# A change to a kernel

A Trainium2 kernel in raw Bass. Each change is traced through the code before it is run; then its result is given, and at the end why.

## The inputs

From the reference program:

~~~python
D_MODEL = 1024
BATCH = 1
SEQ = 512
DEPTH = 2
PLE_DIM = 256
Q_BLOCK = 128
RNN_WIDTH = 512
RNN_BLOCKS = 8
CONV_WIDTH = 4
LRU_C = 8.0
DSA_HEADS = 8
DSA_HEAD_DIM = 64
IDX_HEADS = 4
IDX_DIM = 64
DSA_TOPK_MAX = 256
MLA_HEADS = 16
MLA_Q_LORA = 512
MLA_KV_LORA = 256
MLA_NOPE = 64
MLA_ROPE = 32
MLA_V = 64
ROPE_BASE = 10000.0
D_FF = 4 * D_MODEL
DN_ALPHA = (2 * DEPTH) ** 0.25
DN_BETA = (8 * DEPTH) ** -0.25
LN_EPS = 1e-5
RMS_EPS = 1e-6
N_EVEN = (DEPTH + 1) // 2
N_ODD = DEPTH // 2
EVEN_SPLITS = (RNN_WIDTH, RNN_WIDTH, DSA_HEADS * DSA_HEAD_DIM, DSA_HEAD_DIM, DSA_HEAD_DIM,
               IDX_HEADS * IDX_DIM, IDX_DIM, IDX_HEADS)
EVEN_IN = sum(EVEN_SPLITS)
EVEN_MIX = RNN_WIDTH + DSA_HEADS * DSA_HEAD_DIM
MLA_DOWN = MLA_Q_LORA + MLA_KV_LORA + MLA_ROPE
MLA_MIX = MLA_HEADS * MLA_V
CTX_LEN = 256
GRID_W = 64
BLOCK = 128
WINDOW = 128
EPS = 1e-6
N_MOD = 6
D_FF_2 = 4 * D_MODEL
A_HEADS = 4
A_HEAD_DIM = D_MODEL // 8
A_WIDTH = A_HEADS * A_HEAD_DIM
B_HEADS = 8
def setup_inputs(seed=0):
    out = dict(first_inputs(seed))
    for name, value in second_inputs(seed + 1).items():
        if name != "x":
            out[name + "_2"] = value
    return out
def setup_inputs(seed=0):
    import zlib
    import numpy as np
    out = dict(_drawn_inputs(seed))
    spreads = {}
    factors = {'hy_conv_b': 6.707,
     'hy_ga_b': 8.0,
     'hy_gx_b': 8.0,
     'mla_q_norm': 8.0,
     'mla_kv_norm': 8.0,
     'norm1_g_2': 3.348,
     'mlstm_norm_g_2': 8.0,
     'swa_q_norm_g_2': 8.0,
     'swa_k_norm_g_2': 8.0,
     'swa_sink_2': 8.0,
     'c_q_norm_g_2': 8.0,
     'c_k_norm_g_2': 8.0}
    for name, (base, spread) in spreads.items():
        noise = np.random.default_rng([zlib.crc32(name.encode()), seed]).standard_normal(out[name].shape)
        drawn = base * np.exp(spread * noise) if base else spread * noise
        out[name] = __import__('jax').numpy.asarray(drawn.astype(out[name].dtype))
    for name, factor in factors.items():
        out[name] = (out[name] * factor).astype(out[name].dtype)
    return out
~~~

## The kernel

This version passes the check below. Parts that the changes do not touch are left out, as marked.

~~~python
from contextlib import ExitStack
import concourse.bass as bass
from concourse import mybir
F32 = mybir.dt.float32
F32R = mybir.dt.float32r
ALU = mybir.AluOpType
ACT = mybir.ActivationFunctionType
AX = mybir.AxisListType
P = 128
D = 1024
KD = D // P
LAT, CTX = 512, 256
TOK = LAT + CTX
LT, CT = LAT // P, CTX // P
# ... lines 15 to 28 left out
FF = 4 * D
# ... lines 30 to 36 left out
CONST_SIZES = [("ident", P), ("mean", P), ("mean128", P), ("mean64", P), ("rot64", P), ("rot128", P), ("after", P), ("before", P),
# ... lines 38 to 60 left out
PLAN_A = [("hy_xr", 4), ("hy_yr", 4), ("hy_q", 4), ("hy_ki", 4), ("hy_v", 1), ("hy_gate", 8), ("idx", 6),
# ... lines 62 to 64 left out
          ("mla", 4 * MLA_H), ("mla_out", 8), ("ln_v2", 1), ("ple_g1", 8), ("ple_p1", 8),
# ... lines 66 to 68 left out
          ("rms2", 1), ("c_k", 2), ("c_v", 2), ("c_q", 8), ("c_n", 20), ("cat", LT * C_H), ("c_out", 8),
          ("mlp3", GROUPS * (GH + KD))]
PLAN_B = [("load", 17), ("dsa", 4 * DSA_H), ("dsa_o", 4), ("mla", 4 * MLA_H), ("mla_o", 8), ("ka", 6), ("va", 6), ("vb", 2), ("cols", 1),
          ("sw", 8 * B_H), ("sw_o", 8), ("hs", 8),
          ("cat", 2 * LT * C_H), ("cat_o", 8), ("out", 8)]
PLAN_W = [("hy_xr", 4), ("hy_yr", 4), ("hy_q", 4), ("hy_ki", 4), ("hy_out", 8), ("ple_g0", 8), ("mlp0", GROUPS * UNITS),
          ("mla_out", 8), ("ple_g1", 8), ("mlp1", GROUPS * UNITS), ("ab", AB_UNITS), ("ab_out", 8), ("mlp2", GROUPS * UNITS),
          ("c_k", 2), ("c_q", 8), ("c_out", 8), ("mlp3", GROUPS * UNITS)]
PLAN_X = [(n, KD) for n in ("hy", "hy_out", "mlp0", "mla_out", "mlp1", "ab", "ab_out", "mlp2", "cin", "c_out", "mlp3")]
def bases(plan):
    at, base = 0, {}
# ... lines 80 to 84 left out
def build(nc, d, consts, out):
    with ExitStack() as ctx:
# ... lines 87 to 99 left out
        work = sb("work", [P, WORK])
# ... lines 101 to 109 left out
        def area(*shape, at=None):
            if at is not None:
                cursor[0] = at
            n = 1
            for s in shape:
                n *= s
            v = work[:, cursor[0]:cursor[0] + n]
            cursor[0] += n
            assert cursor[0] <= WORK, cursor[0]
            if len(shape) == 2:
                return v.rearrange("p (a b) -> p a b", b=shape[1])
            if len(shape) == 3:
                return v.rearrange("p (a b c) -> p a b c", b=shape[1], c=shape[2])
            if len(shape) == 4:
                return v.rearrange("p (a b c e) -> p a b c e", b=shape[1], c=shape[2], e=shape[3])
            return v
        def split(name, shape, at):
            return nc.alloc_sbuf_tensor_at(name, shape, F32R, offset=WORK_AT + 4 * at)
        xn = area(LT, D, at=0)
        cn, pn, rows = area(CT, D, at=20764), area(2, LT, 256), area(2, P)
# ... lines 130 to 138 left out
        sH, sL = ({n: split(f"{h}{n}", [P, KD, n], (1 + e) * KD * n) for n in (LAT, TOK)}
                  for e, h in enumerate(("act_hi", "act_lo")))
# ... lines 141 to 143 left out
        wH, wL = (split(h, [P, 2, KD * P], SPLIT_W + e * 2 * KD * P) for e, h in enumerate(("w_hi", "w_lo")))
        MC = N_MOD * D // GROUPS
# ... lines 146 to 149 left out
        kT, iqT, ikT, vN, iw = area(LAT), area(2, LAT), area(LAT), area(LT, DSA_D), area(LT, IDX_H)
        gr, gi, t2, mixT0 = area(RC, LAT), area(RC, LAT), area(RC, LAT), area(KD, LAT)
        isc, relu, pens = area(LT, LAT), area(2, 2, LAT), area(4, LAT)
# ... lines 153 to 157 left out
        qf, kf, vM = area(MLA_H, LAT, at=0), area(MLA_H, LAT), area(LT, MLA_H * MLA_V)
        cqT, ckvT, sq1, rs1 = area(4, LAT), area(2, LAT), area(4, LAT), area(2, LAT)
        rt, krt = area(2, LAT), area(2, LAT)
        on1 = area(LT, D, at=2 * MLA_H * LAT + LT * D)
        prob1, turn1 = area(2, LAT), area(2, LAT)
        mixT1 = area(KD, LAT, at=0)
# ... lines 164 to 175 left out
        hs = area(6, A_H, P, at=late)
        R0, R1, R2, R3 = area(2, TOK, at=0), area(2, TOK), area(2, TOK), area(2, TOK)
        sqb, rsb, rtb = area(4, TOK, at=0), area(2, TOK), area(2, LAT)
        Cn = area(2, A_H, P + 1, at=0)
        lw = area(2, 4, P + 1)
        peak = const[:, CONST["cosM"][0]:CONST["dist"][1]].rearrange("p (a b) -> p a b", a=2)
        vaT = [peak[:, h, :] for h in range(2)] + [pT.rearrange("p a b c -> p (a b c)")[:, TOK * h:TOK * h + TOK] for h in range(2)]
        vbT = [pT.rearrange("p a b c -> p (a b c)")[:, 2 * TOK:2 * TOK + LAT], sb("vb_ctx", [P, CTX])[:, :]]
        row_out = [R3, R0, gF, R1]
        on2c = area(CT, 512, at=2 * (2 * A_H * (P + 1)))
        prob2, turn2 = area(2, 640), area(2, 640)
        assert cursor[0] <= KD * TOK
        on2 = pT.rearrange("p a b c -> p (a b) c")
        mixT3 = area(KD, LAT, at=0)
        qC, vC, kC = area(KD, LAT, at=3 * KD * TOK), area(6, 256, at=4 * KD * TOK), area(C_KV, TOK, at=0)
        sqc, rsc, rtc = area(4, TOK), area(2, TOK), area(2, LAT)
        prob3, turn3, on3 = area(2, TOK), area(2, TOK), area(LT, D)
        ident_in, const_in, rows_in, x_in, c_in, p_in, bias_in = (
            sem(n) for n in ("ident_in", "const_in", "rows_in", "x_in", "c_in", "p_in", "bias_in"))
        gates_in = sem("gates_in")
        ada_landed = [sem(f"ada_landed{i}") for i in range(2)]
        a_ready, a_free = [sem(f"a_ready{i}") for i in range(2)], [sem(f"a_free{i}") for i in range(2)]
        b_ready, b_free = [sem(f"b_ready{i}") for i in range(2)], [sem(f"b_free{i}") for i in range(2)]
        w_landed = [sem(f"w_landed{i}") for i in range(NW)]
        o_ready, o_free = sem("o_ready"), sem("o_free")
        stage_over = sem("stage_over")
        out_set, out_stored = sem("out_set"), sem("out_stored")
        S = {n: sem(n) for n in (
            "centered", "squared", "sum_ready", "sum_read", "mean_read", "norm_set", "acc_zero", "relu_used", "act_hi", "act_split", "w_hi", "w_split", "g_hi", "hidden_set",
            "ada_used", "ada_sum", "row_ready", "row_set", "row_turned", "conv_set", "sqrt_set", "lam_exp", "lam_set",
            "bias_set", "dsa_max", "mla_max", "sw_max", "cat_max", "rope_raw", "root_set", "head_sq",
            "onat_set", "kr_set", "rot_set", "rot_used", "log_set", "pens_set", "row_arg", "exp_arg", "lstm_d",
            "lstm_ready", "lstm_free", "score_set", "kw_set", "state_set", "hs_sq", "residual_set",
# ... lines 209 to 234 left out
        def meet(eng):
            met[eng.engine] = met.get(eng.engine, 0) + 1
            eng.drain().then_inc(stage_over, 1)
            eng.wait_ge(stage_over, 4 * met[eng.engine])
# ... lines 239 to 241 left out
        def chunk(stage, last, *copies):
            slot, pairs = wbuf[:, len(chunks) % NW], []
            for col, src, kt, cols, *pitch in copies:
                if isinstance(cols, int):
                    pairs.append((slot[:, 0:kt, col:col + cols], src))
                else:
                    pitch = pitch[0] if pitch else cols[1]
                    for k in range(kt):
                        dst = slot[:, k, :].rearrange("p (h c) -> p h c", c=pitch)
                        h0, c0 = col // pitch, col % pitch
                        pairs.append((dst[:, h0:h0 + cols[0], c0:c0 + cols[1]], src[:, k]))
# ... lines 253 to 276 left out
        chunk("mla", ("mla_cq", 3), (0, *tile_cols(w, 0, 512)))
        chunk("mla", ("mla_kr", 0), (0, *tile_cols(w, 512, 800)), (288, *tile_cols(w, 784, 800)),
# ... lines 279 to 291 left out
        out_chunks("mla_out", d["mla_w_out"][0])
# ... lines 293 to 313 left out
        out_chunks("c_out", d["c_w_out_2"][0])
# ... lines 315 to 337 left out
        def unit(eng, stage, u, g=0):
            if stage[:3] == "mlp":
# ... lines 340 to 342 left out
                w, a = w.rearrange("p a b -> p (a b)").rearrange("p (k c) -> p k c", c=D), (u - GH) * 256
# ... lines 344 to 371 left out
        def window(qt):
            return list(range(max(qt - 1, 0), min(qt + 2, LT)))
# ... lines 374 to 382 left out
        def swa_masks(qt, h):
            m = []
            for i, b in enumerate(window(qt)):
                if b != qt:
                    m.append((CTX + i * P, CTX + i * P + P, C["after"] if b < qt else C["before"]))
# ... lines 388 to 391 left out
        def swa_v(qt, kb, h):
            t = LT + kb if kb < CT else window(qt)[kb - CT]
            kv = h // (B_H // B_KV)
            return vb[:, t, kv * B_D:kv * B_D + B_D]
        diag = C["before"]
        ATT = {
            "dsa": dict(H=DSA_H, QT=LT, dv=DSA_D, nkb=lambda qt: qt + 1, logits=dsa_logits,
                        masks=lambda qt, h: [],
                        v=lambda qt, kb, h: vN[:, kb, :], prob=prob0, turn=turn0, onat=lambda qt: on0.rearrange("p a b -> p (a b)")[:, qt * 512:qt * 512 + 512], sink=False),
            "mla": dict(H=MLA_H, QT=LT, dv=MLA_V, nkb=lambda qt: qt + 1, logits=mla_logits,
# ... lines 402 to 404 left out
            "sw": dict(H=B_H, QT=6, dv=B_D, nkb=lambda qt: CT + len(window(qt)) if qt < LT else CT,
                       logits=lambda qt, h: swa_logits(qt, h) if qt < LT else swa_logits(qt - LT, h, False),
                       masks=lambda qt, h: swa_masks(qt, h) if qt < LT else [], v=swa_v, prob=prob2, turn=turn2,
                       onat=lambda qt: on2[:, qt, :] if qt < LT else on2c[:, qt - LT, :], sink=True),
            "cat": dict(H=C_H, QT=LT, dv=P, nkb=lambda qt: 6, logits=cat_logits, masks=lambda qt, h: [],
                        v=lambda qt, kb, h: vC[:, kb, (h // 4) * P:(h // 4) * P + P], prob=prob3,
                        turn=turn3, onat=lambda qt: on3[:, qt, :], sink=False),
        }
        n_o = {"dsa": 0, "mla": 4, "sw": 8, "cat": 14}
# ... lines 414 to 435 left out
        def rows_of_queries(name):
            return list(range(ATT[name]["QT"]))[::-1 if name == "mla" else 1]
# ... lines 438 to 467 left out
        def _(sp):
# ... lines 469 to 476 left out
            def small_loads():
# ... lines 478 to 485 left out
                for dst, g in ((bI[:, 0:1], 0), (bI[:, 1:2], 2), (bF[:, 0:1], 1), (bF[:, 1:2], 3)):
                    sp.dma_start(dst, gb[g]).then_inc(bias_in, 16)
# ... lines 488 to 490 left out
            while n < len(chunks):
# ... lines 492 to 494 left out
                if copies is not None:
                    used(n)
                    for dst, src in copies:
                        sp.dma_start(dst, src).then_inc(w_landed[n % NW], 16)
# ... lines 499 to 502 left out
                def group(i, n0, more, first):
# ... lines 504 to 507 left out
                    sp.dma_start(wbuf[:, (n0 + 1) % NW].rearrange("p a b -> p (a b)").rearrange("p (k c) -> p k c", c=D),
                                 w2[part, :].rearrange("(k p) c -> p k c", p=P)).then_inc(w_landed[(n0 + 1) % NW], 16)
                    if stage in ADA:
                        l = ADA[stage]
                        src = d["ada_w_2"][l].rearrange("(e k p) c -> e p k c", p=P, e=2)
                        for e in range(2):
                            if not first:
                                sp.wait_ge(S["ada_used"], 2 * (i - 1) + (2 * GROUPS * l + e + 1))
                            elif e == 0:
                                sp.wait_ge(S["act_split"], BASE_X[("hy_out", "mla_out")[l]] + KD)
# ... lines 518 to 522 left out
            for t in range(LT):
                sp.wait_ge(out_set, t + 1)
                sp.dma_start(out[0][t * P:t * P + P], xn[:, t, :]).then_inc(out_stored, 16)
            sp.wait_ge(out_stored, 16 * LT)
        @block.tensor
        def _(pe):
# ... lines 529 to 559 left out
            def split_products(stage, js, n, operands, more=0, halves=None, wait=None):
# ... lines 561 to 565 left out
                for ks in halves:
                    for j in js:
                        s, _ = A(stage, j)
                        for a, b in ((0, min(n, 512)), (512, n)):
                            if b <= a:
                                continue
                            for k in ks:
                                if wait is not None and j == js[0] and a == 0:
                                    wait(k)
                                w_hi, w_lo, x_hi, x_lo = operands(j, k)
                                first, last = k == halves[0][0], k == halves[-1][-1]
                                pe.matmul(psA[:, s, a:b], w_hi, x_hi[:, a:b], start=first, stop=False)
                                pe.matmul(psA[:, s, a:b], w_hi, x_lo[:, a:b], start=False, stop=False)
# ... lines 579 to 583 left out
            def split_linear(stage, x_hi, x_lo, n, wait=None, units=KD, behind=None):
                for u in range(units):
                    pe.wait_ge(S["w_split"], BASE_W[stage] + u + 1)
                    hi, lo = split_place(wH, stage, u), split_place(wL, stage, u)
                    split_products(stage, [u], n, lambda j, k: (hi[:, k, :], lo[:, k, :], x_hi[:, k, :], x_lo[:, k, :]),
                                   wait=wait if u == 0 else None)
                    if behind and u >= 2:
                        behind(u - 2)
                if behind:
                    behind(units - 2)
                    behind(units - 1)
# ... lines 595 to 610 left out
            def attention(name, beside=None):
                s = ATT[name]
                us = units(name)
                def turn_probs(u, qt, h, b0):
                    emptied(pe, *unit_product(name, u))
                    for g, kbs in enumerate(turned_groups(name, qt)):
                        turn(name, b0 + g, [((kb - kbs[0]) * P, s["prob"][:, u % 2, kb * P:kb * P + P]) for kb in kbs])
                def weigh_values(u, qt, h, b0):
                    for g in range(len(turned_groups(name, qt))):
                        turned(pe, name, b0 + g)
                    n = n_o[name] + rows_of_queries(name).index(qt)
                    if h == 0 and n > 0:
                        pe.wait_ge(o_free, n)
                    nkb = s["nkb"](qt)
                    for kb in range(nkb):
                        ins = pe.matmul(psO[:, h * s["dv"]:(h + 1) * s["dv"]], s["turn"][:, u % 2, kb * P:kb * P + P],
                                        s["v"](qt, kb, h), start=(kb == 0), stop=(kb == nkb - 1))
                    if h == s["H"] - 1:
                        ins.then_inc(o_ready, 1)
                for step in range(len(us) + 2):
                    if beside:
                        beside[0](step)
                    if step < len(us):
                        u, qt, h, _ = us[step]
                        if name == "dsa":
                            pe.wait_ge(S["bias_set"], u + 1)
                        product(*unit_product(name, u), s["logits"](qt, h))
                    if 0 <= step - 1 < len(us):
                        turn_probs(*us[step - 1])
                    if beside:
                        beside[1](step - 1)
                    if step >= 2:
                        weigh_values(*us[step - 2])
                pe.wait_ge(S["onat_set"], n_o[name] + s["QT"])
                width = s["H"] * s["dv"] // P
                if name == "sw":
                    for t in range(width):
                        turn("sw_o", t, [(qt * P, s["onat"](LT + qt)[:, t * P:t * P + P]) for qt in range(CT)])
                for t in range(width):
                    turn(name + "_o", t + (width if name == "sw" else 0),
                         [(qt * P, s["onat"](qt)[:, t * P:t * P + P]) for qt in range(LT)])
# ... lines 652 to 681 left out
            def mlp(name, index, n):
                with pe.Fori(0, GROUPS) as i:
                    more = i * ((GH + KD) // 2)
                    for u in range(GH):
                        pe.wait_ge(S["w_split"], i * UNITS + (BASE_W[name] + u + 1))
                        hi, lo = split_place(wH, name, u), split_place(wL, name, u)
                        split_products(name, [u], n, lambda j, k: (hi[:, k, :], lo[:, k, :], sH[n][:, k, :], sL[n][:, k, :]),
# ... lines 689 to 719 left out
            def ple(l):
                split_linear(f"ple_g{l}", sH[LAT], sL[LAT], LAT, split_here(f"mlp{l}"))
# ... lines 722 to 724 left out
            for k in range(KD):
                turn("load", k, [(t * P, xn[:, t, k * P:k * P + P]) for t in range(LT)])
            meet(pe)
            split_linear("hy_xr", xH, xL, LAT, split_here("hy"), 4)
            split_linear("hy_yr", xH, xL, LAT, None, 4)
            pe.wait_ge(rows_in, ROWS_IN)
            turn("load", 8, [(0, rows[:, 0, :]), (P, rows[:, 1, :])])
            split_linear("hy_q", xH, xL, LAT, None, 4)
            split_linear("hy_ki", xH, xL, LAT, None, 4)
            w = weights(pe, "hy", 4)
            product("hy_v", 0, [tokens(w, 0, 68, xT, t, 68 * t) for t in range(LT)])
# ... lines 736 to 740 left out
            for l in range(2):
                for k in range(2):
                    turn("load", 13 + 2 * l + k, [(t * P, pn[:, l, t, k * P:k * P + P]) for t in range(LT)])
# ... lines 744 to 750 left out
            for qt in range(1, LT):
# ... lines 752 to 757 left out
            attention("dsa")
            meet(pe)
            split_linear("hy_out", sH[LAT], sL[LAT], LAT, split_here("hy_out"), behind=mean_of("hy_out"))
# ... lines 761 to 766 left out
            w = weights(pe, "mla", 0)
# ... lines 768 to 770 left out
            w = weights(pe, "mla", 1)
# ... lines 772 to 782 left out
                    product("uq", 3 * c + m, features(w, m * P, cqT, LAT, 4),
                            wait=(lambda k: pe.wait_ge(S["latent_set"], k + 1)) if c + m == 0 else None)
                product("uq", 3 * c + 2, [(0, LAT, [(w[:, k, 256:384], cqT[:, k, :]) for k in range(4)]),
                                          (512, 512 + LAT, [(w[:, k, 384:512], cqT[:, k, :]) for k in range(4)])])
            pe.wait_ge(S["latent_set"], 6)
            for c in range(4):
                w = weights(pe, "ukv", c)
                for m in range(2):
                    product("ukv", 4 * c + m, features(w, m * P, ckvT, LAT, 2))
                for m in range(2):
                    product("ukv", 4 * c + 2 + m, [
                        (256 * e, 256 * e + 256,
                         [(ckvT[:, k, (2 * m + e) * P:(2 * m + e) * P + P],
                           w[:, k, 256:512]) for k in range(2)])
# ... lines 797 to 803 stand in the diff
            meet(pe)
            mlp("mlp1", 1, LAT)
            meet(pe)
            layer_norm(3, acc)
            rms(0, TOK)
            split_linear("ab", abH, abL, TOK, split_here("ab"), AB_UNITS)
            meet(pe)
            for h in range(0, 6):
                turn("ka", h, [(P * hh, kaT[:, hh, h * P:h * P + P]) for hh in range(A_H)])
            for t in range(6):
                turn("va", t, [(P * h, vaT[h][:, t * P:t * P + P]) for h in range(A_H)])
            for e, n in enumerate((LT, CT)):
                turn("vb", e, [(P * t, vbT[e][:, t * P:t * P + P]) for t in range(n)])
            head_norms("ab_n", 0, 6, lambda m: qkb[:, m, :], sqb, C["mean64"], C["rot64"])
# ... lines 818 to 846 left out
            attention("sw", (lstm_in, lstm_out))
            meet(pe)
            meet(pe)
            for h in range(A_H):
                turn("hs", 2 * h, [(t * P, hs[:, t, h, :]) for t in range(LT)])
                turn("hs", 2 * h + 1, [(t * P, hs[:, LT + t, h, :]) for t in range(CT)])
            meet(pe)
            split_linear("ab_out", sH[TOK], sL[TOK], TOK, split_here("ab_out"), behind=mean_square_of(1, TOK))
            mlp("mlp2", 2, TOK)
            rms(2, TOK)
            split_linear("c_k", sH[TOK], sL[TOK], TOK, split_here("cin"), 2)
            w = weights(pe, "cin", 0)
            for g in range(2):
                product("c_v", g, [tokens(w, 256, 512, hraw, t, 256 * (t - 4 * g)) for t in range(4 * g, min(4 * g + 4, 6))])
            split_linear("c_q", sH[TOK], sL[TOK], LAT)
            meet(pe)
# ... lines 863 to 869 stand in the diff
            for t in range(LT):
                for e in range(2):
                    turn("out", 2 * t + e, [((k - 4 * e) * P, xT[:, k, t * P:t * P + P]) for k in range(4 * e, 4 * e + 4)])
            meet(pe)
        @block.scalar
        def _(act):
            def f(out, in_, func, **kw):
                return nc.scalar.activation(out, in_, func, **kw)
            def w_hi(stage, u, g=0):
                w = unit(act, stage, u, g)
                n = BASE_W[stage] + u
                if n >= 2:
                    s, c = A(*unit_use[n - 2])
                    act.wait_ge(a_ready[s], g * ((GH + KD) // 2) + (c + 1))
                f(split_target(wH, stage, u), w, ACT.Copy).then_inc(S["w_hi"], 1)
            act.dma_start(const[:, 0:P], consts[:, 0:P]).then_inc(ident_in, 16)
            act.dma_start(cn, d["ctx_2"][0].rearrange("(a p) d -> p a d", p=P)).then_inc(c_in, 16)
            for l in range(2):
                act.dma_start(pn[:, l], d["p"][l, 0].rearrange("(a p) d -> p a d", p=P)).then_inc(p_in, 16)
            act.dma_start(const[:, P:], consts[:, P:]).then_inc(const_in, 16)
# ... lines 890 to 896 stand in the diff
                    for g, kbs in enumerate(turned_groups(name, qt)):
                        ps, free = get_b(act, name, b0 + g)
                        f(s["turn"][:, u % 2, kbs[0] * P:(kbs[-1] + 1) * P], ps[:, 0:len(kbs) * P], ACT.Copy).then_inc(free, 1)
                for u, qt, h, b0 in us:
                    if beside:
                        beside(u)
                    c, n = qt * s["H"] + h, s["nkb"](qt) * P
                    act.wait_ge(S[name + "_max"], u + 1)
                    if s["sink"]:
                        f(sarg[:, c:c + 1], sink[:, h:h + 1], ACT.Exp, bias=nmax[:, c:c + 1])
                    slot, _ = A(*unit_product(name, u))
                    f(s["prob"][:, u % 2, 0:n], psA[:, slot, 0:n], ACT.Exp, bias=nmax[:, c:c + 1],
                      accum_out=rsum[:, c:c + 1]).then_inc(a_free[slot], 1)
                    if u >= 1:
                        evacuate(*us[u - 1])
                evacuate(*us[-1])
                width = s["H"] * s["dv"] // P
                for n in range(2 * width if name == "sw" else width):
# ... lines 915 to 920 stand in the diff
            def split_linear(stage, evacuate=None, units=KD, before=None, start=0):
                for u in range(units + 2):
                    if start <= u < units:
                        w_hi(stage, u)
                    if u == 1 and before:
                        before()
                    if u >= 2 and evacuate:
                        evacuate(u - 2)
            def shift_and_split(first, x, spans, shift, x_hi=None, n=None, behind=None):
                for k in range(KD):
                    act.wait_ge(S["norm_set"], first + k + 1)
                    for a, b, e in spans:
                        ins = f(x[:, k, a:b], x[:, k, a:b], ACT.Identity, bias=shift(k, e))
                    if x_hi is not None:
                        act.drain()
                        f(x_hi[:, k, :], x[:, k, 0:n], ACT.Copy).then_inc(S["act_hi"], 1)
# ... lines 937 to 941 left out
            def inverse_root(stage, j, dst, n, eps, scale=1.0):
                ps, free = get_a(act, stage, j)
                f(dst, ps[:, 0:n], ACT.Ln, scale=scale, bias=eps)
                act.drain()
                f(dst, dst, ACT.Exp, scale=-0.5).then_inc(free, 1)
            def layer_norm(i, x, bias, j0, dst, x_hi=None, ahead=(), behind=None):
                for a in ahead:
                    w_hi(*a)
# ... lines 950 to 953 left out
                shift_and_split(ln_squares[i], dst, [(0, LAT, 0)], lambda k, e: vec(bias, j0 + k), x_hi, LAT, behind)
            def square_of(stage, n):
                def square(m):
                    emptied(act, stage, m)
                    f(hraw[:, m, 0:n], xT[:, m, 0:n], ACT.Square).then_inc(S["squared"], 1)
                return square
            def rms(i, layer, first, n, dst, x_hi=None, ahead=()):
# ... lines 961 to 964 left out
                for a in ahead:
                    w_hi(*a)
# ... lines 967 to 974 left out
                shift_and_split(rms_squares[i], dst, spans, lambda k, e: mod[:, layer, first * KD + k, e:e + 1], x_hi, n)
            def ple(l):
# ... lines 977 to 979 left out
                split_linear(f"ple_g{l}", gate, start=2)
                w_hi(f"mlp{l}", 0)
                w_hi(f"mlp{l}", 1)
            def mlp(name, index, n):
                def part(i, last):
                    more = i * ((GH + KD) // 2)
                    for m in range(GH):
                        if m < GH - 1:
                            w_hi(name, m + 2, i)
# ... lines 989 to 996 left out
                        f(gH[n][:, m, :], g, ACT.Copy).then_inc(S["g_hi"], 1)
                    w_hi(name, GH + 1, i)
                    w_hi(name, GH + 2, i)
                    w_hi(name, GH + 3, i)
                    if not last:
                        w_next(0, i)
                    if name in ADA:
                        act.wait_ge(S["row_ready"], i + (GROUPS * ADA[name] + 1))
                        f(adarow[0:2], psO[0:2, 0:MC], ACT.Copy).then_inc(S["row_set"], 1)
                    if not last:
                        w_next(1, i)
                def w_next(u, i):
# ... lines 1009 to 1011 left out
                    f(split_place(wH, name, u), w, ACT.Copy).then_inc(S["w_hi"], 1)
# ... lines 1013 to 1016 left out
            for n in range(len(hy_units) + 2):
                if 2 <= n < len(hy_units):
                    w_hi(*hy_units[n])
                if n == 1:
                    split_hi(xT, xH, LAT)
# ... lines 1022 to 1030 left out
                if name == "hy_xr":
                    f(xpad[:, m, 3:3 + LAT], ps[:, 0:LAT], ACT.Copy).then_inc(free, 1)
                elif name == "hy_yr":
                    f(yg[:, m, :], ps[:, 0:LAT], ACT.Gelu_apprx_tanh).then_inc(free, 1)
                else:
                    f(qT[:, m, :], ps[:, 0:LAT], ACT.Copy, scale=DSA_D ** -0.5).then_inc(free, 1)
            for v, name in enumerate(("c", "c_ctx")):
                f(silu.rearrange("p (k v) -> p k v", v=2)[:, :, v], vecT[:, ROW[name]:ROW[name] + KD], ACT.Sigmoid)
            for c in range(RC):
                for g, dst, name in ((0, gr, "ga_b"), (1, gi, "gx_b")):
                    ps, free = get_a(act, "hy_gate", 2 * c + g)
                    f(dst[:, c, :], ps[:, 0:LAT], ACT.Sigmoid, bias=vec(name, c)).then_inc(free, 1)
# ... lines 1043 to 1058 left out
            attention("dsa", lambda t: mixT0[:, RC + t, :], decay)
            meet(act)
            split_linear("hy_out", before=lambda: split_hi(mixT0, sH[LAT], LAT))
            layer_norm(0, xT, "ln1_b", 0, acc, sH[LAT], ahead=[("ple_g0", 0), ("ple_g0", 1)])
# ... lines 1063 to 1067 left out
            for m in range(4):
                ps, free = get_a(act, "mla_cq", m)
                f(cqT[:, m, :], ps[:, 0:LAT], ACT.Copy)
                f(sq1[:, m, :], ps[:, 0:LAT], ACT.Square).then_inc(free, 1)
            for m in range(2):
                ps, free = get_a(act, "mla_kv", m)
                f(ckvT[:, m, :], ps[:, 0:LAT], ACT.Copy)
                f(rt[:, m, :], ps[:, 0:LAT], ACT.Square).then_inc(free, 1)
            inverse_root("mla_sq", 0, rs1[:, 0, :], LAT, eps_rms, D / QL)
            inverse_root("mla_skv", 0, rs1[:, 1, :], LAT, eps_rms, D / KVL)
            scale = (NOPE + ROPE) ** -0.5
            for c in range(4):
                for m in range(2):
                    ps, free = get_a(act, "uq", 3 * c + m)
                    h = 4 * c + 2 * m
                    f(qf[0:64, h, :], ps[0:64, 0:LAT], ACT.Copy, scale=scale)
                    f(qf[0:64, h + 1, :], ps[64:128, 0:LAT], ACT.Copy, scale=scale).then_inc(free, 1)
                act.wait_ge(S["rot_set"], c + 1)
                for e in range(4):
                    ins = f(qf[64:96, 4 * c + e, :], rt[32 * e:32 * e + 32, 0, :], ACT.Copy, scale=scale)
                ins.then_inc(S["rot_used"], 1)
                if c == 0:
                    act.wait_ge(S["kr_set"], 1)
                for h in range(4 * c, 4 * c + 4):
                    f(kf[64:96, h, :], krt[0:32, 0, :], ACT.Copy)
            for c in range(4):
                for m in range(2):
                    ps, free = get_a(act, "ukv", 4 * c + m)
                    h = 4 * c + 2 * m
# ... lines 1097 to 1105 stand in the diff
            mlp("mlp1", 1, LAT)
            meet(act)
            for k in range(KD):
                f(squares[TOK][:, k, LAT:TOK], xT[:, k, LAT:TOK], ACT.Square)
            layer_norm(3, acc, "ln2_b", 8, xT, behind=lambda k: f(
                squares[TOK][:, k, 0:LAT], xT[:, k, 0:LAT], ACT.Square).then_inc(S["squared"], 1))
            rms(0, 0, 0, TOK, ab_raw, abH, ahead=[("ab", 0), ("ab", 1)])
            def ab_read(u):
                if u in AB_TILES["q"]:
                    ps, free = get_a(act, "ab", u)
                    f(qaT[:, u, :], ps[:, 0:TOK], ACT.Copy).then_inc(free, 1)
                elif u in AB_TILES["k"]:
                    ps, free = get_a(act, "ab", u)
                    f(kaT[:, u - 4, :], ps[:, 0:TOK], ACT.Copy, scale=P ** -0.5).then_inc(free, 1)
# ... lines 1120 to 1122 left out
                elif u in AB_TILES["g"]:
                    ps, free = get_a(act, "ab", u)
                    act.wait_ge(bias_in, BIAS_IN)
                    for g in range(4):
                        dr, dst, b = g // 2, (gI, gF)[g % 2], (bI, bF)[g % 2]
# ... lines 1128 to 1130 left out
                        f(dst[0:4, dr, CTX:TOK], lat, ACT.Identity, bias=b[:, dr:dr + 1])
                        ins = f(dst[0:4, dr, 0:CTX], cx, ACT.Identity, bias=b[:, dr:dr + 1])
                    ins.then_inc(free, 1)
            split_linear("ab", ab_read, AB_UNITS, start=2)
            meet(act)
            for t in range(6):
                ps, free = get_b(act, "ka", t)
                f(kaN[:, t, :], ps[:, 0:512], ACT.Copy).then_inc(free, 1)
# ... lines 1139 to 1168 left out
            f(small[:, 452:500], ps[:, 144:192], ACT.Copy).then_inc(free, 1)
            ps, free = get_a(act, "carry", 0)
            f(small[:, 500:548], ps[:, 0:48], ACT.Copy).then_inc(free, 1)
# ... lines 1172 to 1178 left out
            attention("sw", lambda n: mixT2[:, 4 + n, LAT:TOK] if n < 4 else mixT2[:, n, 0:LAT], lstm_decay)
# ... lines 1180 to 1189 left out
            split_linear("ab_out", square_of("ab_out", TOK), before=lambda: split_hi(mixT2, sH[TOK], TOK))
            rms(1, 0, 3, TOK, hraw, sH[TOK], ahead=[("mlp2", 0), ("mlp2", 1)])
            mlp("mlp2", 2, TOK)
            rms(2, 1, 0, TOK, hraw, sH[TOK], ahead=[("c_k", 0), ("c_k", 1)])
            c_units = [("c_k", m) for m in range(2)] + [("c_q", m) for m in range(8)]
            for n in range(len(c_units) + 2):
                if 2 <= n < len(c_units):
                    w_hi(*c_units[n])
                if n >= 2:
                    name, m = c_units[n - 2]
                    ps, free = get_a(act, name, m)
                    dst = kC[:, m, :] if name == "c_k" else qC[:, m, :]
                    f(dst, ps[:, 0:dst.shape[-1]], ACT.Copy).then_inc(free, 1)
# ... lines 1203 to 1211 stand in the diff
        @block.gpsimd
        def _(pool):
            meet(pool)
            nc.gpsimd.memset(gw, 0.0)
            pool.drain()
            for g, name in enumerate(("hy_ga_w", "hy_gx_w")):
                for e in range(2):
                    src = d[name][0].rearrange("(c e) i o -> e i c o", e=2)[e]
                    pool.dma_start(gw[64 * e:64 * e + 64, g, :, 64 * e:64 * e + 64], src).then_inc(gates_in, 16)
            meet(pool)
            for u, qt, h, _ in units("dsa"):
                n = (qt + 1) * P
                if u >= 2:
# ... lines 1225 to 1232 left out
                pen = C["before"] if qt == 0 else pens[:, qt, 0:n]
                nc.gpsimd.tensor_tensor(b, b, pen, ALU.add).then_inc(S["bias_set"], 1)
            for _ in range(PRE_LSTM):
# ... lines 1236 to 1242 left out
            for _ in range(BEFORE_MLP2):
# ... lines 1244 to 1246 left out
            for _ in range(BEFORE_MLP3):
                meet(pool)
            pool.wait_ge(S["act_split"], BASE_X["c_out"] + KD)
# ... lines 1250 to 1252 left out
        def _(v):
# ... lines 1254 to 1270 left out
            def attention(name, beside=None):
                s = ATT[name]
                def finish(qt):
                    n = n_o[name] + rows_of_queries(name).index(qt)
                    H, dv = s["H"], s["dv"]
                    c = slice(qt * H, qt * H + H)
                    v.wait_ge(o_ready, n + 1)
                    if s["sink"]:
                        tt(rsum[:, c], rsum[:, c], sarg[:, c], ALU.add)
                        v.drain()
                    nc.vector.reciprocal(rinv[:, c], rsum[:, c])
                    v.drain()
                    for h in range(H):
                        ins = ts(s["onat"](qt)[:, h * dv:h * dv + dv], psO[:, h * dv:h * dv + dv],
                                 rinv[:, qt * H + h:qt * H + h + 1], None, ALU.mult)
                    ins.then_inc(o_free, 1)
                    v.drain().then_inc(S["onat_set"], 1)
                for u, qt, h, _ in units(name):
                    c, n = qt * s["H"] + h, s["nkb"](qt) * P
                    if beside and name == "sw":
                        beside[0](u)
                    ps, _ = get_a(v, *unit_product(name, u))
                    ins = None
                    for a, b, m in s["masks"](qt, h):
                        ins = tt(ps[:, a:b], ps[:, a:b], m, ALU.add)
                    if ins is not None:
                        v.drain()
                    ins = nc.vector.tensor_reduce(nmax[:, c:c + 1], ps[:, 0:n], AX.X, ALU.max, negate=True)
                    if s["sink"]:
                        v.drain()
                        ins = tt(nmax[:, c:c + 1], nmax[:, c:c + 1], nsink[:, h:h + 1], ALU.min)
                    ins.then_inc(S[name + "_max"], 1)
                    if h == 1 and u > 1:
                        rows = rows_of_queries(name)
                        finish(rows[rows.index(qt) - 1])
                    if beside and name == "sw":
                        beside[1](u)
                    elif beside:
                        beside(qt, h)
                finish(rows_of_queries(name)[-1])
            def w_lo(stage, u, g=0):
                v.wait_ge(S["w_hi"], g * UNITS + (BASE_W[stage] + u + 1))
                tt(split_target(wL, stage, u), unit(v, stage, u, g), split_target(wH, stage, u),
                   ALU.subtract).then_inc(S["w_split"], 1)
            def x_lo(name, k, x, hi, lo):
                v.wait_ge(S["act_hi"], BASE_X[name] + k + 1)
                tt(lo[:, k, :], x[:, k, 0:lo.shape[-1]], hi[:, k, :], ALU.subtract).then_inc(S["act_split"], 1)
            def split_linear(stage, evacuate=None, units=KD, before=None, start=0):
                for u in range(units + 2):
                    if start <= u < units:
                        w_lo(stage, u)
                    if u == 1 and before:
                        before()
                    if u >= 2 and evacuate:
                        evacuate(u - 2)
            def layer_norm(i, x, gain, j0, dst, split=None, ahead=()):
# ... lines 1327 to 1338 left out
                for k in range(KD):
                    stt(dst[:, k, 0:LAT], x[:, k, 0:LAT], vec(gain, j0 + k), rstd[:, 0:LAT], ALU.mult,
                        ALU.mult).then_inc(S["norm_set"], 1)
                    if split and k >= 1:
                        x_lo(split, k - 1, dst, sH[LAT], sL[LAT])
                if split:
                    x_lo(split, KD - 1, dst, sH[LAT], sL[LAT])
            def rms(i, layer, norm, first, n, dst, split=None, ahead=(), hi=None, lo=None):
# ... lines 1347 to 1356 left out
                hi, lo = (sH[n], sL[n]) if hi is None else (hi, lo)
                spans = [(0, LAT, 0)] + ([(LAT, n, 1)] if n > LAT else [])
                for k in range(KD):
                    for a, b, e in spans:
                        ins = stt(dst[:, k, a:b], xT[:, k, a:b], aff[:, k, e:e + 1], rstd[:, a:b], ALU.mult, ALU.mult)
                    ins.then_inc(S["norm_set"], 1)
                    if split and k >= 1:
                        x_lo(split, k - 1, dst, hi, lo)
                if split:
                    x_lo(split, KD - 1, dst, hi, lo)
            def residual(stage, mix):
# ... lines 1368 to 1370 left out
                split_linear(stage, add, before=lambda: [x_lo(stage, k, mix, sH[LAT], sL[LAT]) for k in range(KD)])
            def gated(stage, layer, n, mix):
# ... lines 1373 to 1379 left out
                split_linear(stage, add, before=lambda: [x_lo(stage, k, mix, sH[n], sL[n]) for k in range(KD)])
            def ple(l):
                split_linear(f"ple_g{l}", start=2)
# ... lines 1383 to 1520 left out
            for qt in range(1, LT):
# ... lines 1522 to 1535 left out
                tt(s[:, qt * P:nk], s[:, qt * P:nk], C["before"], ALU.add)
# ... lines 1537 to 1547 left out
            def pick_keys(qt, h):
                if qt + 1 == LT:
# ... lines 1550 to 1568 left out
            attention("dsa", pick_keys)
# ... lines 1570 to 1588 left out
            latent(1, ckvT, 2, "kv_norm", "mla_skv")
            for c in range(4):
                ps, free = get_a(v, "uq", 3 * c + 2)
                if c >= 1:
                    v.wait_ge(S["rot_used"], c)
                tt(rt[:, 0, :], ps[:, 0:512], C["cosM"], ALU.mult)
                tt(rt[:, 1, :], ps[:, 512:1024], C["sinM"], ALU.mult).then_inc(free, 1)
                v.drain()
                tt(rt[:, 0, :], rt[:, 0, :], rt[:, 1, :], ALU.add).then_inc(S["rot_set"], 1)
            for c in range(4):
                for m in range(2):
                    ps, free = get_a(v, "ukv", 4 * c + 2 + m)
                    nc.vector.tensor_copy(vM[:, 2 * m:2 * m + 2, 256 * c:256 * c + 256],
# ... lines 1602 to 1608 stand in the diff
            meet(v)
            mlp("mlp1", 1, LAT)
            meet(v)
            layer_norm(3, acc, "ln2_g", 8, xT)
            rms(0, 0, "norm1", 0, TOK, ab_raw, "ab", ahead=[("ab", 0), ("ab", 1)], lo=abL, hi=abH)
            def ab_read(u):
                if u in AB_TILES["v"]:
                    ps, free = get_a(v, "ab", u)
                    nc.vector.tensor_copy(vaT[u - 8], ps[:, 0:TOK]).then_inc(free, 1)
                elif u in AB_TILES["qb"] or u in AB_TILES["kb"]:
                    ps, free = get_a(v, "ab", u)
                    nc.vector.tensor_copy(qkb[:, u - 16, :], ps[:, 0:TOK]).then_inc(free, 1)
                elif u in AB_TILES["vb"]:
# ... lines 1622 to 1624 left out
            split_linear("ab", ab_read, AB_UNITS, start=2)
# ... lines 1626 to 1648 left out
            for e, n in enumerate((LT, CT)):
                ps, free = get_b(v, "vb", e)
                nc.vector.tensor_copy(vb[:, LT * e:LT * e + n, :],
# ... lines 1652 to 1702 left out
            pen = (C["after"], C["before"])
# ... lines 1704 to 1737 left out
            attention("sw", (lstm_first, lstm_rest))
# ... lines 1739 to 1752 left out
            gated("ab_out", 0, TOK, mixT2)
            rms(1, 0, "norm2", 3, TOK, hraw, "mlp2", ahead=[("mlp2", 0), ("mlp2", 1)])
            mlp("mlp2", 2, TOK)
            rms(2, 1, "norm1", 0, TOK, hraw, "cin", ahead=[("c_k", 0), ("c_k", 1)])
            for g in range(2):
                n = 4 if g == 0 else 2
                ps, free = get_a(v, "c_v", g)
                nc.vector.tensor_copy(vC[:, 4 * g:4 * g + n, :],
                                      ps[:, 0:256 * n].rearrange("p (t c) -> p t c", c=256)).then_inc(free, 1)
            for u in range(8):
                w_lo("c_q", u)
            meet(v)
            head_norms("c_n", 6, 10, lambda m: qC[:, m, :] if m < 8 else kC[:, m - 8, :], rsc, rtc,
# ... lines 1766 to 1772 stand in the diff
            for t in range(LT):
                for e in range(2):
                    ps, free = get_b(v, "out", 2 * t + e)
                    nc.vector.tensor_copy(xn[:, t, 512 * e:512 * e + 512], ps).then_inc(free, 1)
                v.drain().then_inc(out_set, 1)
# ... lines 1778 to 1784 stand in the diff
    def put(name, a):
        lo, hi = CONST[name]
        c[:a.shape[0], lo:hi] = a
    i = np.arange(P)
    put("ident", np.eye(P))
    put("mean", np.full((P, P), 1 / D))
    put("mean128", np.full((P, P), 1 / P))
    put("mean64", (i[:, None] // 64 == i[None] // 64) / 64)
    for name, w in (("rot64", 64), ("rot128", 128)):
        r = np.zeros((P, P))
        for o in range(P):
            b, e = o // w * w, o % w
            if e < w // 2:
# ... lines 1798 to 1802 left out
    put("before", np.where(i[:, None] >= i[None], 0.0, NEG))
# ... lines 1804 to 1835 left out
def kernel(**inputs):
# ... lines 1837 to 1849 left out
    out = nc.dram_tensor("out_0_dram", (1, LAT, D), _mybir.dt.float32, kind="ExternalOutput").ap()
# ... lines 1851 to 1853 left out
~~~

## The check

Each version is built for the chip and then run in the instruction-level simulator with its race detector on. The run must end, and the outputs must be finite and agree with the reference within bounds. A version can fail by a data race, a semaphore race, a deadlock, NaN or inf, wrong values, a read of memory that it has not written, or a refusal by the build. The simulator fills memory that was never written with NaN and refuses most reads of bytes that still belong to an earlier tile.

## Change 1, to the kernel above

~~~diff
--- before.py
+++ after.py
@@ -797,7 +797,6 @@
                         for e in range(2)])
             meet(pe)
             attention("mla")
-            meet(pe)
             split_linear("mla_out", sH[LAT], sL[LAT], LAT, split_here("mla_out"), behind=mean_of("mla_out"))
             layer_norm(2, xT)
             ple(1)
@@ -863,7 +862,6 @@
             head_norms("c_n", 6, 10, lambda m: qC[:, m, :] if m < 8 else kC[:, m - 8, :], sqc, C["mean128"], C["rot128"])
             meet(pe)
             attention("cat")
-            meet(pe)
             split_linear("c_out", sH[LAT], sL[LAT], LAT, split_here("c_out"), behind=mean_square_of(3, LAT))
             mlp("mlp3", 3, LAT)
             pe.wait_ge(S["residual_set"], 2 * KD)
@@ -890,7 +888,7 @@
             w_hi("hy_xr", 0)
             w_hi("hy_xr", 1)
             meet(act)
-            def attention(name, dst, beside=None):
+            def attention(name, dst, beside=None, out=None):
                 s = ATT[name]
                 us = units(name)
                 def evacuate(u, qt, h, b0):
@@ -915,6 +913,11 @@
                     ps, free = get_b(act, name + "_o", n)
                     x = dst(n)
                     f(x, ps[:, 0:x.shape[-1]], ACT.Copy).then_inc(free, 1)
+                    if out:
+                        act.drain()
+                        f(sH[LAT][:, n, :], x, ACT.Copy).then_inc(S["act_hi"], 1)
+                        if n < 2:
+                            w_hi(out, n)
             def split_hi(x, x_hi, n):
                 for k in range(KD):
                     f(x_hi[:, k, :], x[:, k, 0:n], ACT.Copy).then_inc(S["act_hi"], 1)
@@ -1097,9 +1100,8 @@
                     f(kf[0:64, h, :], ps[0:64, 0:LAT], ACT.Copy)
                     f(kf[0:64, h + 1, :], ps[64:128, 0:LAT], ACT.Copy).then_inc(free, 1)
             meet(act)
-            attention("mla", lambda t: mixT1[:, t, :])
-            meet(act)
-            split_linear("mla_out", before=lambda: split_hi(mixT1, sH[LAT], LAT))
+            attention("mla", lambda t: mixT1[:, t, :], out="mla_out")
+            split_linear("mla_out", start=2)
             layer_norm(2, xT, "ln1_b", 8, acc, sH[LAT], ahead=[("ple_g1", 0), ("ple_g1", 1)])
             ple(1)
             meet(act)
@@ -1203,9 +1205,8 @@
             meet(act)
             head_norms("c_n", 6, 10, lambda m: qC[:, m, :] if m < 8 else kC[:, m - 8, :], sqc, rsc)
             meet(act)
-            attention("cat", lambda t: mixT3[:, t, :])
-            meet(act)
-            split_linear("c_out", square_of("c_out", LAT), before=lambda: split_hi(mixT3, sH[LAT], LAT))
+            attention("cat", lambda t: mixT3[:, t, :], out="c_out")
+            split_linear("c_out", square_of("c_out", LAT), start=2)
             rms(3, 1, 3, LAT, hraw, sH[LAT], ahead=[("mlp3", 0), ("mlp3", 1)])
             mlp("mlp3", 3, LAT)
             meet(act)
@@ -1602,7 +1603,6 @@
                                           ps[:, 0:512].rearrange("p (e c) -> p e c", e=2)).then_inc(free, 1)
             meet(v)
             attention("mla")
-            meet(v)
             residual("mla_out", mixT1)
             layer_norm(2, xT, "ln1_g", 8, acc, "mlp1", ahead=[("ple_g1", 0), ("ple_g1", 1)])
             ple(1)
@@ -1766,7 +1766,6 @@
                        lambda m: cq8 if m < 8 else vec("ck", 0), C["cosC"], C["sinC"])
             meet(v)
             attention("cat")
-            meet(v)
             gated("c_out", 1, LAT, mixT3)
             rms(3, 1, "norm2", 3, LAT, hraw, "mlp3", ahead=[("mlp3", 0), ("mlp3", 1)])
             mlp("mlp3", 3, LAT)
@@ -1778,7 +1777,7 @@
             meet(v)
         assert len(set(met.values())) == 1, met
 LRU_HALF = 8.0 / 2
-PRE_LSTM, BEFORE_MLP2, BEFORE_MLP3 = 11, 3, 3
+PRE_LSTM, BEFORE_MLP2, BEFORE_MLP3 = 10, 3, 2
 def host_constants():
     import numpy as np
     c = np.zeros((P, NCONST), np.float32)
~~~

### Trace

1. Hunks in order.
   - PE: the `meet(pe)` after `attention("mla")` and the one after `attention("cat")` go.
   - ScalarE `attention` gains `out`. After each `_o` copy it drains, copies `x` to `sH[LAT][:, n, :]`, increments `act_hi`, and for n < 2 calls `w_hi(out, n)`.
   - ScalarE callers for mla and cat pass `out`, lose their meet, lose `split_hi`, and start `split_linear` at 2.
   - VectorE: both meets go, before `residual("mla_out", mixT1)` and `gated("c_out", 1, LAT, mixT3)`.
   - Pool: `PRE_LSTM` 11 to 10, `BEFORE_MLP3` 3 to 2.

2. Barrier counts. Each meeting engine waits for `stage_over` at `4 * met`. PE, ScalarE and VectorE each lose two meets. Pool loses one before the LSTM work and one before mlp3. mla precedes the LSTM and cat precedes mlp3, so the counts agree and the final `assert` on `met` has no new objection.

3. Does `act_hi` still reach its per-stage values? mla width is 16*64/128 = 8 and cat width is 8*128/128 = 8, so each gives KD = 8 increments, in order k = 0..7, as `split_hi` did. VectorE waits for `BASE_X[name] + k + 1`. With `w_hi` for units 0 and 1 inside attention and units 2..7 in `split_linear(start=2)`, `S["w_hi"]` gets 8 per stage in the same order. Counts hold.

4. Is the new ScalarE read of `x` safe? The copy to `x` is followed by `act.drain()` before `f(sH[LAT][:, n, :], x, ACT.Copy)`. The Trainium skill says a same-engine read-after-write needs more than queue order and describes drain as waiting for the engine to go idle. That line closes it. The later VectorE read of `x` waits on `act_hi`, which the sH copy raises after the drain.

5. Addresses for mla, in 4-byte work elements. `qf` is 0..8192, `kf` 8192..16384, `vM` 16384..20480, `on1` 20480..24576, `prob1` 24576..25600, `turn1` 25600..26624. `mixT1` is 0..4096. The splits start at `(1 + e) * KD * n`, so `sH[LAT]` is 4096..8192 and `sL[LAT]` 8192..12288.

6. Do mla writes now hit something PE still reads? At n = 0 ScalarE writes sH over `qf`. PE has waited for the last `onat_set` and issued turn 0 after every logits and value matmul. The Trainium skill states that matmuls complete in program order, so receipt of turn 0 proves those reads finished. VectorE writes sL over `kf` after `act_hi`, behind the same turn. `on1` lies outside both splits, so turns 1..7 are unharmed by them. Activation splitting closes for mla.

7. `w_hi(out, 0)` writes `wH` at `SPLIT_W` while later turns still read `on1` or `on3`. The value of `SPLIT_W` is in left-out lines, so that overlap is undecided. Its wait on `a_ready[s]` concerns units of an earlier stage, already finished, so no cycle appears there.

8. Addresses for cat. `kC` at 0 takes C_KV*TOK; with two K units (`("c_k", 2)`) that is 1536. Then `sqc` 1536..4608, `rsc` 4608..6144, `rtc` 6144..7168, `prob3` 7168..8704, `turn3` 8704..10240, `on3` 10240..14336. `mixT3` is 0..4096. `sH[LAT]` 4096..8192 meets the norm temporaries and prob3; PE's prob3 reads precede turn 0. `sL[LAT]` 8192..12288 covers parts of prob3 and turn3, and also the first 2048 elements of `on3`.

9. Who still reads `on3` when sL is written? PE's tail for cat runs `turn(name + "_o", t, [(qt * P, s["onat"](qt)[:, t * P:t * P + P]) ...])`, t = 0..7. Turn t reads columns 128t..128t+128 of each of four rows. Query tile 0 is at 10240..11264 and tile 1 at 11264..12288.

10. VectorE's side: `x_lo` waits for `BASE_X["c_out"] + k + 1`, then writes `sL[:, k, :]` at 8192+512k.
    - k = 0: 8192..8704, prob3 only, whose reads are finished.
    - k = 3: 9728..10240, the end of turn3, likewise finished.
    - k = 4: 10240..10752, tile 0 columns 0..511, read by turns 0..3. `act_hi` for k = 4 follows evacuation of turn 4, so this one is ordered.
    - k = 5: 10752..11264, tile 0 columns 512..1023, read by turns 4..7. `act_hi` for k = 5 proves only turns 0..5. Turn 6 reads 11008..11136 and turn 7 reads 11136..11264, inside the written range.
    - k = 6: 11264..11776, tile 1 columns 0..511, read by turns 0..3; ordered.
    - k = 7: 11776..12288, tile 1 columns 512..1023; turn 7 was evacuated first; ordered.

11. Does another edge order turns 6 and 7 before x_lo(5)? `b_free` flows from ScalarE to PE: with two slots, turn 7 starts only after slot 1 is freed by evacuation 5. That permits it to run beside the sH copy for 5 and then x_lo(5). The reverse edge, completion of turn 7 to VectorE, would come through `act_hi` for k = 7. `w_lo` units 0 and 1 depend on `w_hi` at n = 0 and 1, still earlier. VectorE's own last event from PE is `o_ready`, before all output turns. The removed `meet(pe)`/`meet(v)` pair held sL until all eight turns had drained, and so did the old `split_hi`, which came after every evacuation.

12. Other removed protection: `gated` and `residual` update xT after their products, which need the split weights and activations; nothing on the printed lines adds a cycle. The operands added are ordinary SBUF ScalarE copies into F32R, the form `split_hi` used, so the build has nothing new to refuse.

13. Weighing. mla's activation overlaps close and its weight overlap is undecidable. In cat, VectorE's write of `sL[LAT][:, 5, :]` over `on3` tile 0 columns 768..1023 has no order against PE turns 6 and 7. The values may well survive when PE runs ahead, but the unordered pair exists on every schedule. The forecast is a data race reported on work elements 11008..11264, ahead of any wrong value.

Verdict before the run: it fails with a data race (chance of passing: 4 in 100).

### Result

The version failed with a data race.

~~~text
RaceCondition: Single-core race (core 0)
WRITE(act_lo512_51) without proper synchronization with prior op READ(work) which is PE instruction #11815, but this WRITE is only synchronized with PE instructions through #11814.
Prior Instruction I-8702 :  PE Matmult wait:S[b_free0]>=145 out=[dt.float32@psB_set:[[1024, 128], [1, 128]]] in=[dt.float32@const_set:[[5126, 128], [1, 128]], dt.float32@work_set+11008:[[30208, 128], [1, 128]]] start_tensor_calc=True stop_tensor_calc=True is_transpose=True tile_size=(128, 128) tile_position=(0, 0) 
Current Instruction I-16221 : DVE TensorTensor wait:S[act_hi]>=78 out=[dt.float32r@act_lo512_51_set+2560:[[4096, 128], [1, 512]]] in=[dt.float32@work_set+2560:[[30208, 128], [1, 512]], dt.float32r@act_hi512_49_set+2560:[[4096, 128], [1, 512]]] op=AluOpType.subtract  update:S[act_split]++1
~~~

## Trying a fix

Step 10 found this at k = 5. The PE read at `work` + 11008 is turn 6 of `on3`; the VectorE write is `x_lo` into `sL[LAT]`, 2560 elements in, after `act_hi` >= 78. Moving `on3` clear of both splits keeps the barrier out; `on1` is already clear.

~~~diff
--- before.py
+++ after.py
@@ -190,5 +190,5 @@
         qC, vC, kC = area(KD, LAT, at=3 * KD * TOK), area(6, 256, at=4 * KD * TOK), area(C_KV, TOK, at=0)
         sqc, rsc, rtc = area(4, TOK), area(2, TOK), area(2, LAT)
-        prob3, turn3, on3 = area(2, TOK), area(2, TOK), area(LT, D)
+        prob3, turn3, on3 = area(2, TOK), area(2, TOK), area(LT, D, at=3 * KD * LAT)
         ident_in, const_in, rows_in, x_in, c_in, p_in, bias_in = (
             sem(n) for n in ("ident_in", "const_in", "rows_in", "x_in", "c_in", "p_in", "bias_in"))
~~~

`on3` now takes 12288..16384, starting where `sL[LAT]` ends and stopping short of `qC` at 18432, so no activation split touches it. The old owner of that range, `sL[TOK]`, is read last by the `c_q` products, two meets before `attention("cat")` writes `on3`. No count changes. What remains is a fault hidden behind this one, such as the early weight split, whose place `SPLIT_W` is unprinted, or the Pool lines after its wait. Chance of passing: 87 in 100.

The patched version passed the check.

The run confirms that moving `on3` ends the reported race; the patched version was not run on a chip. The patch cures the fault: the `sL[LAT]` write and the later turns no longer share bytes, and no wait or barrier is added. It gives up no part of the change. The forecast's "no activation split touches it" holds for `sH[LAT]` and `sL[LAT]`, not for every split: `sL[TOK]`, at 12288..18432, covers the new `on3`, but its reads end earlier. `SPLIT_W` and the places of tiles such as `hraw` stand on left-out lines, so that none of their uses conflicts with those of the new `on3` rests on the run alone.

## Why change 1 failed

The deciding rule comes from the code and the message: a write over bytes another engine reads needs a wait covering that read. The removed `meet(pe)` and `meet(v)`, and the old `split_hi` after the last evacuation, used to hold every `sL` write behind all eight turns.

A chip is exposed too, since the Trainium skill's architecture page says engines run in parallel and unsynchronized access to shared memory is a real hazard.

The trace in hindsight. Step 10 decided it, and step 11 found no other edge. Step 8 is loose in "covers parts of `prob3` and `turn3`": `sL[LAT]` covers `prob3` from 8192 to 8704 and the whole of `turn3`, 8704..10240. The finding is unaffected. Turn 7 against k = 5 follows from the same code but is unnamed in the message. Step 7 left the weight-split overlap open because `SPLIT_W` is not printed; the patched version, with the mla addresses unchanged, drew no report in the simulator. The skipped k = 1 and 2 write only `turn3` bytes.

To carry over. When a full barrier is replaced by per-tile increments, check for each tile k that its write range misses every overlaid source column read by turns after k, or that another wait covers those turns, since the increment for k proves only turns up to k.
